# A change to a kernel

A Trainium2 kernel in Tile. Each change is traced through the code before it is run; then its result is given, and at the end why.

## The inputs

From the reference program:

~~~python
D_MODEL = 1024
BATCH = 1
SEQ = 2048
DEPTH = 1
CHUNK = 64
D_MIX = D_MODEL
D_ATT = D_MIX // 2
N_ATT_HEADS = 8
ATT_HEAD_DIM = D_ATT // N_ATT_HEADS
LEFT_CHUNKS = 8
BAND = (LEFT_CHUNKS + 1) * CHUNK
REL_CLIP = 128
D_GLA_V = D_MIX - D_ATT
N_GLA_HEADS = 4
D_GLA_K = D_GLA_V // 2
GLA_HEAD_K = D_GLA_K // N_GLA_HEADS
GLA_HEAD_V = D_GLA_V // N_GLA_HEADS
GLA_LOW_RANK = 16
GLA_TAU = 16.0
D_PLE = 256
LN_EPS = 1e-5
RMS_EPS = 1e-6
DEEPNORM_ALPHA = (2.0 * DEPTH) ** 0.25
DEEPNORM_BETA = (8.0 * DEPTH) ** -0.25
D_IN_PROJ = 4 * D_ATT + 2 * D_GLA_K + 2 * D_GLA_V + GLA_LOW_RANK
kernel_name = "hymba_chunked_attn_gla_deepnorm"
_first_inputs = setup_inputs
_narrow_inputs = setup_inputs
~~~

The reference program's inputs, by name, type and shape:

~~~text
x: float32 [1, 2048, 1024]
p: float32 [1, 1, 2048, 256]
ln_in_g: float32 [1024]
ln_in_b: float32 [1024]
w_in: float32 [1, 1024, 3600]
w_gla_gate: float32 [1, 16, 256]
b_gla_gate: float32 [1, 256]
rel_bias: float32 [1, 8, 257]
gla_norm_g: float32 [1, 4, 128]
w_out: float32 [1, 1024, 1024]
w_ple: float32 [1, 256, 1024]
w_ple_gate: float32 [1, 1024, 1024]
b_ple_gate: float32 [1, 1024]
ln_g: float32 [1, 1024]
ln_b: float32 [1, 1024]
~~~

## The kernel

This version passes the check below. Parts that the changes do not touch are left out, as marked.

~~~python
import heapq
from contextlib import ExitStack
import numpy as np
import concourse.bacc as bacc
import concourse.bass as bass
import concourse.tile as tile
from concourse import mybir
from concourse._compat import with_exitstack
from concourse.bass_utils import run_bass_kernel_spmd
import concourse._compat as _compat
def _quiet(msg, *args, **kwargs):
    kwargs.pop("level", None)
_compat.warn_once_per_call_stack = _quiet
_compat.log.warn_once_per_call_stack = _quiet
try:
    bass.log.warn_once_per_call_stack = _quiet
except Exception:
    pass
F32 = mybir.dt.float32
F32R = mybir.dt.float32r
I32 = mybir.dt.int32
AF = mybir.ActivationFunctionType
OP = mybir.AluOpType
AX = mybir.AxisListType
NEG = -1e30
ALPHA = 2.0 ** 0.25
NU = 61
DELAY = 1
LN_EPS = 1e-5
RMS_EPS = 1e-6
TAU_INV = 1.0 / 16.0
QSCALE = 0.125
@with_exitstack
def hymba_layer_kernel(
    ctx: ExitStack,
    tc: tile.TileContext,
    x: bass.AP,
    p: bass.AP,
    wi: bass.AP,
    wv: bass.AP,
    wo: bass.AP,
# ... lines 42 to 48 left out
):
    nc = tc.nc
    seq = x.shape[0]
    NSB = seq // 1024
    base = ctx.enter_context(tc.tile_pool(name="base", bufs=1))
    pool_w = ctx.enter_context(tc.tile_pool(name="pool_w", bufs=8))
    pool_r = ctx.enter_context(tc.tile_pool(name="pool_r", bufs=2))
    pool_u = ctx.enter_context(tc.tile_pool(name="pool_u", bufs=NU))
    pool_p = ctx.enter_context(tc.tile_pool(name="pool_p", bufs=5))
    pool_t = ctx.enter_context(tc.tile_pool(name="pool_t", bufs=4))
    small = ctx.enter_context(tc.tile_pool(name="small", bufs=4))
    dram = ctx.enter_context(tc.tile_pool(name="dram", bufs=1, space=bass.MemoryType.DRAM))
    pproj = ctx.enter_context(tc.tile_pool(name="pproj", bufs=2, space=bass.MemoryType.PSUM))
    ptp = ctx.enter_context(tc.tile_pool(name="ptp", bufs=1, space=bass.MemoryType.PSUM))
    def U(name, dt=F32):
        return pool_u.tile([128, 512], dt, name=name, tag="u")
# ... lines 65 to 67 left out
    sides = []
    def defer(n, fn, heap=pend):
        clock["n"] += 1
        heapq.heappush(heap, (clock["t"] + n, clock["n"], fn))
    def run_pend(limit, heap=pend):
        while heap and heap[0][0] <= limit:
            heapq.heappop(heap)[2]()
    def step(sd):
        try:
            w = next(sd["gen"])
            sd["due"] += (1 if w is None else w) * sd["scale"]
            sd["done"] += 1
            if sd["done"] == sd["limit"]:
                sd["over"] = True
        except StopIteration:
            sd["over"] = True
    def tick():
        clock["t"] += 1
        run_pend(clock["t"])
        run_pend(clock["t"], lazy)
        for sd in list(sides):
            while not sd["over"] and sd["due"] <= clock["t"]:
                step(sd)
    def set_side(gen, scale=1.0, delay=0.0, limit=None, carry=False):
        sides.append({"gen": gen, "scale": scale, "due": clock["t"] + 1 + delay, "done": 0,
                      "limit": limit, "over": False, "carry": carry})
    def end_sides(every=False):
        for sd in list(sides):
            while not sd["over"] and (every or not sd["carry"]):
                step(sd)
        sides[:] = [sd for sd in sides if not sd["over"]]
    def end_pend():
        run_pend(1 << 60)
    hT_hi = [[None, None] for _ in range(8)]
    hT_lo = [[None, None] for _ in range(8)]
    mix = [[None, None] for _ in range(8)]
    ident = base.tile([128, 128], F32, name="ident")
    anti = base.tile([128, 128], F32, name="anti")
    jp = U("jp", I32)[:, 0:128]
    nc.gpsimd.iota(jp, pattern=[[1, 128]], base=0, channel_multiplier=-1)
    nc.gpsimd.tensor_scalar(ident, jp, 0.0, None, op0=OP.is_equal)
    nc.vector.tensor_scalar(anti, jp, 0.0, None, op0=OP.is_lt)
    nc.vector.memset(anti[64:128, 0:64], 0.0)
    vecs = base.tile([128, 30], F32, name="vecs")
# ... lines 112 to 114 left out
    hbpg = base.tile([128, 8], F32, name="hbpg")
    nc.vector.tensor_scalar(hbpg, vecs[:, 16:24], 0.5, None, op0=OP.mult)
    nhalf = base.tile([128, 8], F32, name="nhalf")
    nc.vector.memset(nhalf, -0.5)
    state = [[base.tile([128, 128], F32, name=f"st{s}_{i}") for i in range(2)] for s in range(2)]
    for s in range(2):
        nc.vector.memset(state[s][0], 0.0)
    wgt = base.tile([128, 256], F32R, name="wgt")
    def copy_split(src, hi, lo, lo_eng):
        nc.vector.tensor_copy(hi, src)
        lo_eng.tensor_tensor(lo, src, hi.bitcast(F32), op=OP.subtract)
    def rstd_of(var, eps, n):
        v1 = small.tile([128, 4], F32, name="v1")
        nc.vector.tensor_scalar(v1[:, :n], var, eps, None, op0=OP.add)
        r = small.tile([128, 4], F32, name="rstd")
        nc.gpsimd.tensor_tensor(r[:, :n], v1[:, :n], nhalf[:, :n], op=OP.pow)
        return r
    def x_load(sb, g, blocks=range(4)):
        xs = []
        for b in blocks:
            t0 = sb * 1024 + g * 512 + b * 128
            xs.append([U("x"), U("x")])
            for hf in range(2):
                nc.sync.dma_start(xs[-1][hf], x[t0:t0 + 128, hf * 512:(hf + 1) * 512])
        return xs
    def pair_stat(sts):
        mv = small.tile([128, 2, 2], F32, name="bmv2")
        for b, st in enumerate(sts):
            nc.vector.bn_aggr(mv[:, b, :], st)
        return mv, rstd_of(mv[:, :, 1], LN_EPS, 2)
    def pair_nm(mv, r):
        nm = small.tile([128, 2], F32, name="nmr2")
        nc.vector.scalar_tensor_tensor(nm, mv[:, :, 0], -1.0, r[:, 0:2], op0=OP.mult, op1=OP.mult)
        return nm
    def x_stat(xs, blocks):
        sts = []
        for b in blocks:
            st = small.tile([128, 2, 6], F32, name="bst")
            for i, h in enumerate(xs[b]):
                nc.vector.bn_stats(st[:, i, :], h)
            sts.append(st)
            yield
        mr = pair_stat(sts)
        yield
        nm = pair_nm(*mr)
        yield mr[1], nm
    def x_half(t, r, nm, b, eng):
        if eng is nc.scalar:
            nc.scalar.activation(t, t, AF.Identity, bias=nm[:, b:b + 1], scale=r[:, b:b + 1])
        else:
            eng.tensor_scalar(t, t, r[:, b:b + 1], nm[:, b:b + 1], op0=OP.mult, op1=OP.add)
    def x_norm(xs, on_act=False):
        for b in range(4):
            st = small.tile([128, 2, 6], F32, name="bst")
            for i, h in enumerate(xs[b]):
                nc.vector.bn_stats(st[:, i, :], h)
            mv = small.tile([128, 2], F32, name="bmv")
# ... lines 172 to 174 left out
            if on_act:
                nm = small.tile([128, 1], F32, name="nmr")
# ... lines 177 to 184 left out
        c0 = blocks[0] * 128
# ... lines 186 to 199 left out
    order = []
    wt = {}
    def w_tile(pool, dt, i, name, tag="w"):
        n = order[i].shape[1] * order[i].shape[2]
        return pool.tile([128, 1088], dt, name=name, tag=tag)[:, 0:n].rearrange(
            "p (k c) -> p k c", c=order[i].shape[2])
    def w_load(i, pool=pool_r, tag="r"):
        if i >= len(order) or i in wt:
            return
        wt[i] = w_tile(pool, F32, i, "wraw", tag)
        nc.sync.dma_start(wt[i], order[i])
    def w_split(i, part=None):
        if i not in wt or isinstance(wt[i], tuple) and len(wt[i]) == 2:
            return
        if part != "lo":
            raw = wt[i]
            hi = w_tile(pool_w, F32R, i, "whi")
            if part == "act":
                nc.scalar.activation(hi, raw, AF.Copy)
            else:
                nc.vector.tensor_copy(hi, raw)
            wt[i] = (raw, hi, None)
        if part in (None, "lo"):
            raw, hi, _ = wt[i]
            lo = w_tile(pool_w, F32R, i, "wlo")
            nc.gpsimd.tensor_tensor(lo, raw, hi.bitcast(F32), op=OP.subtract)
            wt[i] = (hi, lo)
    def w_next(i):
        w_split(i)
        w_load(i + 2)
    def w_done(i):
        del wt[i]
        defer(DELAY, lambda: w_next(i + 4), lazy)
    def gemm(i, ks, c0, rhs, evac, last, cols=slice(0, 512), ps=None, lo_last=False):
        w_split(i)
        hi, lo = wt[i]
        if ps is None:
            ps = pproj.tile([128, 512], F32, name="proj")
        n = 3 * ks
        j = 0
        job = [[(k, hi, 0), (k, hi, 1), (k, lo, 0)] for k in range(ks)]
        if lo_last:
            job = [j[:2] for j in job] + [j[2:] for j in job]
        for k, l, m in sum(job, []):
            nc.tensor.matmul(ps[:, cols], lhsT=l[:, c0 + k, :], rhs=rhs(k)[m][:, cols],
                             start=(j == 0), stop=(j == n - 1))
            j += 1
            if j % 4 == 0:
                tick()
        if last:
            w_done(i)
        if evac:
            defer(1, lambda: evac(ps))
    def h_rhs(g):
        return lambda k: (hT_hi[k][g], hT_lo[k][g])
    AQ, AK, AV, AG, GQ, GK, GV, GG = 0, 4, 8, 12, 16, 18, 20, 24
    for sb in range(NSB):
        order += [wv[0], wv[1], wi[GQ], wi[GK]]
        order += [wi[GV + 2], wi[GV + 3], wi[GQ + 1], wi[GK + 1]]
        order += [wi[GG], wi[GG + 1]]
        for h in range(4):
            order += [wi[AK + h], wi[AV + h], wi[AQ + h], wi[AG + h]]
        order += [wi[GG + 2], wi[GG + 3]]
        order += [wo[s] for s in range(8)]
        for g in range(2):
            order += [wple[0], wple[1]] + [wpg[s] for s in range(8)]
    cur = [0]
    def take(n):
        c = cur[0]
        cur[0] += n
        return list(range(c, c + n))
    def load_rows():
        rows = []
        for i in range(2):
            for hf in range(2):
                t = pool_p.tile([128, 640], F32, name="rows", tag="p")
                nc.sync.dma_start(t[:, 0:512], bass.AP(
                    tensor=lnrow.tensor, offset=lnrow.offset + i * 1024 + hf * 512,
                    ap=[[0, 128], [1, 512]]))
                rows.append(t[:, 0:512])
        return rows
    def ln_store(sb, g, b, hf, y, rows, eng, mul=None):
        (mul or nc.vector).tensor_tensor(y, y, rows[hf], op=OP.mult)
        eng.tensor_tensor(y, y, rows[2 + hf], op=OP.add)
        ln_put(sb, g, b, hf, y)
    def ln_put(sb, g, b, hf, y):
        t0 = sb * 1024 + g * 512 + b * 128
        nc.sync.dma_start(out[t0:t0 + 128, hf * 512:(hf + 1) * 512], y)
    def ln_out(sb, g, rows, ys, pst):
        for b in range(4):
            st = small.tile([128, 2, 6], F32, name="bst")
# ... lines 291 to 299 left out
            mv = small.tile([128, 2], F32, name="bmv")
            nc.vector.bn_aggr(mv, st)
            nm = small.tile([128, 1], F32, name="nmu")
# ... lines 303 to 315 left out
    def ln_last(sb, g, rows, ys, pst):
        st = [small.tile([128, 8, 6], F32, name="bst8") for _ in range(4)]
        y = [[U("ysb"), U("ysb")] for _ in range(4)]
        pss = {}
        def part(b, ks, ps):
            c = lambda k: slice(k % 4 * 128, k % 4 * 128 + 128)
            for k in ks:
                nc.tensor.transpose(ps[:, c(k)], ys[k][:, b * 128:(b + 1) * 128], ident)
            for k in ks:
                nc.vector.bn_stats(st[b][:, k, :], ps[:, c(k)])
        sc = {}
        def scale(b0):
            mv, r = pair_stat(st[b0:b0 + 2])
            nm = pair_nm(mv, r)
            for b in range(2):
                sc[b0 + b] = mv[:, b, 0:1], r[:, b:b + 1], nm[:, b:b + 1]
        def fin(b, hf, eng, mul=None):
            src = pss[b] if hf else y[b][0]
            nc.scalar.activation(y[b][hf], src, AF.Identity, bias=sc[b][2], scale=sc[b][1])
            ln_store(sb, g, b, hf, y[b][hf], rows, eng, mul)
        def fin_v(b, hf):
            src = pss[b] if hf else y[b][0]
            t = y[b][hf]
            nc.vector.scalar_tensor_tensor(t, src, sc[b][0], rows[hf], op0=OP.subtract, op1=OP.mult)
            nc.vector.scalar_tensor_tensor(t, t, sc[b][1], rows[2 + hf], op0=OP.mult, op1=OP.add)
            ln_put(sb, g, b, hf, t)
        for b in range(4):
            ps = pst(0)
            part(b, range(4), ps)
            nc.scalar.activation(y[b][0], ps, AF.Copy)
            yield 3
        yield 2
# ... lines 348 to 356 left out
        yield 3
        fin(0, 1, nc.gpsimd)
        fin(0, 0, nc.gpsimd)
        yield 1
        for b in range(2, 4):
            pss[b] = pst(b - 2)
            part(b, range(4, 6), pss[b])
        fin(1, 0, nc.gpsimd, nc.gpsimd)
        yield 3.5
        fin(1, 1, nc.gpsimd)
        yield 2
        for b in range(2, 4):
            part(b, [6], pss[b])
        yield 100
        for b in range(2, 4):
            part(b, [7], pss[b])
        scale(2)
        for b in range(2, 4):
            fin_v(b, 1)
            fin(b, 0, nc.gpsimd)
    def silu_evac(ps, k, g, first):
        t = U("t")
        nc.scalar.activation(t, ps, AF.Tanh, scale=0.5)
        if first:
            mix[k][g] = U("mix")
            nc.vector.scalar_tensor_tensor(mix[k][g], t, 1.0, ps, op0=OP.add, op1=OP.mult)
        else:
            nc.vector.scalar_tensor_tensor(t, t, 1.0, ps, op0=OP.add, op1=OP.mult)
            nc.vector.scalar_tensor_tensor(mix[k][g], t, 0.5, mix[k][g], op0=OP.mult, op1=OP.mult)
    Fd = dram.tile([8, 128, 768], F32, name="relrows")
    khist = dram.tile([4, 2, 128, 512], F32, name="khist")
    vhist = dram.tile([4, 2, 128, 512], F32, name="vhist")
    def rel_load():
        ext = pool_t.tile([128, 6, 256], F32, name="ext", tag="t").rearrange("p a b -> p (a b)")[0:8, 0:768]
        nc.sync.dma_start(ext[:, 511:767], relr[:, 0:256])
        return ext
    def rel_rows(ext):
        nc.vector.memset(ext[:, 767:768], 0.0)
        nc.vector.tensor_copy(ext[:, 0:511], ext[:, 511:512].to_broadcast([8, 511]))
        nc.scalar.dma_start(Fd, ext[:, None, :].to_broadcast([8, 128, 768]))
    def gla_phase(sb):
        es = ExitStack()
        gps = es.enter_context(tc.tile_pool(name="glaps", bufs=1, space=bass.MemoryType.PSUM))
        glrT = [U("glrT", F32R), U("glrT", F32R)]
# ... lines 401 to 404 left out
        ps_tp = lambda: ptp.tile([128, 512], F32, name="tp")
        ps_kv = lambda: gps.tile([128, 512], F32, name="kvp")
        ins = {}
        def ev_q(u):
            def ev(ps):
                ins[u, "q"] = U("gq")
                nc.scalar.activation(ins[u, "q"], ps, AF.Copy, scale=QSCALE)
            return ev
        def ev_k(u):
            def ev(ps):
                ins[u, "k"] = U("gk")
                nc.scalar.activation(ins[u, "k"], ps, AF.Copy)
            return ev
        def gemm_v(i, u, b0, lo_last=False, last=False):
            g = u % 2
            w_split(i)
            w_split(i + 1)
            nw = max(256, order[i].shape[2])
            W = [wt[i + n] if nw > 256 else [t.rearrange("p (k a) c -> p k (a c)", a=2) for t in wt[i + n]]
                 for n in range(2)]
            if b0 == 0:
                ins[u, "v"] = [U("gv").rearrange("p (b c) -> p b c", c=256) for _ in range(2)]
                if nw > 256:
                    ins[u, "g"] = U("glr")
            j = 0
            for b in (b0, b0 + 1):
                if nw > 256 or b == b0:
                    ps = pproj.tile([128, 512], F32, name="proj")
                c0 = 0 if nw > 256 else b % 2 * 256
                job = [[(k, hT_hi, 0), (k, hT_lo, 0), (k, hT_hi, 1)] for k in range(8)]
                if lo_last:
                    job = [x[:2] for x in job] + [x[2:] for x in job]
                job = sum(job, [])
                for n, (k, h, m) in enumerate(job):
                    nc.tensor.matmul(ps[:, c0:c0 + nw], lhsT=h[k][g][:, b * 128:(b + 1) * 128],
                                     rhs=W[k // 4][m][:, k % 4, :], start=(n == 0), stop=(n == 23))
                    j += 1
                    if j % 8 == 0:
                        tick()
                if nw > 256:
                    defer(1, lambda ps=ps, b=b: ev_vg(ps, u, b))
            if last:
                w_done(i)
                w_done(i + 1)
            if nw == 256:
                v = ins[u, "v"][b0 // 2].rearrange("p b c -> p (b c)")
                defer(1, lambda: nc.scalar.activation(v, ps, AF.Copy))
        def ev_vg(ps, u, b):
            v, gl = ins[u, "v"][b // 2][:, b % 2, :], ins[u, "g"]
            nc.scalar.activation(v, ps[:, 0:256], AF.Copy)
            nc.scalar.activation(gl[:, b * 16:b * 16 + 16], ps[:, 256:272], AF.Copy)
            if b == 3:
                defer(3, lambda: ev_g(u % 2, gl))
        def ev_g(g, gl):
            p2 = ps_kv()
            for b in range(4):
                nc.tensor.transpose(p2[0:16, b * 128:(b + 1) * 128], gl[:, b * 16:b * 16 + 16], ident)
            hl = glrT[g]
            nc.scalar.activation(hl[0:16, :], p2[0:16, :], AF.Copy)
            nc.scalar.activation(hl[64:80, :], p2[0:16, :], AF.Copy)
            nc.vector.tensor_tensor(hl[32:48, :], p2[0:16, :], hl[0:16, :].bitcast(F32), op=OP.subtract)
        def state_split(s, i):
            for h in range(2):
                r, c = slice(64 * h, 64 * h + 64), slice(128 * h, 128 * h + 128)
                copy_split(state[s][i][r, :], sd[i][0][r, c], sd[i][1][r, c], nc.vector)
        def unit(s, g):
# ... lines 471 to 474 left out
            b3 = lambda t: t.rearrange("p (b t) -> p b t", b=4)
            def heads(dst, e, eng):
                for h in range(2):
                    r = slice(64 * h, 64 * h + 64)
                    eng.tensor_tensor(dst[r, :, h, :], b3(q)[r], b3(e)[r], op=OP.mult)
# ... lines 480 to 497 left out
            yield 1.5
            nc.scalar.activation(eL, L, AF.Exp, scale=TAU_INV)
            nc.scalar.activation(en, L, AF.Exp, scale=-TAU_INV)
            Le = c42(L)[:, :, :, 63]
            W = small.tile([128, 4, 2], F32, name="W")
            nc.vector.tensor_tensor(W[:, :, 0], Le[:, :, 0], Le[:, :, 1], op=OP.add)
            nc.vector.tensor_copy(W[:, :, 1], Le[:, :, 1])
            dA = small.tile([128, 4, 2], F32, name="dA")
            yield 1.2
            kn = pool_t.tile([128, 6, 256], F32, name="kn", tag="t").rearrange(
                "p a b -> p (a b)")[:, 0:768].rearrange("p (b a t) -> p b a t", b=4, a=3)
            nc.gpsimd.tensor_tensor(c42(kd), W[:, :, :, None].to_broadcast([128, 4, 2, 64]), c42(L),
                                    op=OP.subtract)
            nc.vector.tensor_tensor(kn[:, :, 1, :], Le[:, :, 0:1].to_broadcast([128, 4, 64]),
                                    c42(L)[:, :, 0, :], op=OP.subtract)
            nc.scalar.activation(dA[:, :, 0], W[:, :, 0], AF.Exp, scale=TAU_INV)
            nc.scalar.activation(dA[:, :, 1], Le[:, :, 0], AF.Exp, scale=TAU_INV)
            heads(qd[0], eL, nc.vector)
            nc.gpsimd.tensor_tensor(qf, q, eL, op=OP.mult)
            yield 1.5
            nc.scalar.activation(kn[:, :, 1, :], kn[:, :, 1, :], AF.Exp, scale=TAU_INV)
            nc.scalar.activation(kd, kd, AF.Exp, scale=TAU_INV)
            nc.vector.tensor_tensor(kn[:, :, 0:3:2, :], c42(k), c42(en), op=OP.mult)
            heads(qd[1], en, nc.gpsimd)
# ... lines 522 to 540 left out
            def scores(bp):
                C, N = [gps.tile([128, 2, 2, 128], F32, name=f"CN{i}") for i in range(2)]
# ... lines 543 to 550 left out
                C = C.rearrange("p b a (h t) -> p b a h t", h=2)
                for h in range(2):
                    A = att[bp][:, h]
# ... lines 554 to 556 left out
                    nc.vector.copy_predicated(A, antib, N[:, :, h, :])
            def mid(bp):
                for bb in range(2):
                    b = 2 * bp + bb
# ... lines 561 to 583 left out
            O = [gps.tile([128, 4, 128], F32, name=f"O{h}") for h in range(2)]
# ... lines 585 to 587 left out
        def tail(s, g, O):
# ... lines 589 to 593 left out
            for h in range(2):
                ss = small.tile([128, 4], F32, name="ss")
# ... lines 596 to 603 left out
            for h in range(2):
                p2 = gps.tile([128, 4, 128], F32, name=f"O{h}").rearrange("p a b -> p (a b)")
# ... lines 606 to 613 left out
        gg = take(2)
        def four(idx, s, g):
            u = 2 * s + g
            for b0 in (0, 2):
                gemm_v(idx[0], u, b0, last=(g == 1 and b0 == 2))
            gemm(idx[2], 8, 0, h_rhs(g), ev_q(u), g == 1)
            gemm(idx[3], 8, 0, h_rhs(g), ev_k(u), g == 1)
        def head(idx):
            names = ("O0", "O1", "tp")
            n = [0]
            def bank():
                n[0] += 1
                m = names[n[0] % 3]
                return ps_tp() if m == "tp" else gps.tile([128, 4, 128], F32, name=m).rearrange(
                    "p a b -> p (a b)")
            pss = [gps.tile([128, 4, 128], F32, name=f"CN{i}").rearrange("p a b -> p (a b)")
                    for i in range(2)]
            lo, hi = slice(0, 256), slice(256, 512)
            E = mybir.EngineType
# ... lines 633 to 684 left out
        def ps_any():
            turn[0] += 1
            return gps.tile([128, 4, 128], F32, name=("CN0", "CN1", "O0", "O1")[turn[0] % 4]).rearrange(
                "p a b -> p (a b)")
# ... lines 689 to 698 left out
        for i in range(2):
            t = pool_t.tile([128, 6, 256], F32, name="qd", tag="t").rearrange("p a b -> p (a b)")[:, 0:1024]
# ... lines 701 to 729 left out
        def close():
            end_sides(True)
            es.close()
        edge["close"] = close
    def attn_phase(sb):
        es = ExitStack()
        aps = None
        Q = {}
        K = {}
        V = {}
        def ev_q(pr, g):
            def ev(ps):
                qh = [U("qh", F32R), U("qh", F32R)]
                ql = [U("ql", F32R), U("ql", F32R)]
                for h in range(2):
                    r = slice(64 * h, 64 * h + 64)
                    for d in (h, 1 - h):
                        o = slice(64 * d, 64 * d + 64)
                        nc.scalar.activation(qh[h][o, :], ps[r, :], AF.Copy, scale=QSCALE)
                    for d in (h, 1 - h):
                        o = slice(64 * d, 64 * d + 64)
                        nc.vector.scalar_tensor_tensor(ql[h][o, :], ps[r, :], QSCALE,
                                                       qh[h][r, :].bitcast(F32),
                                                       op0=OP.mult, op1=OP.subtract)
                Q[pr, g] = qh, ql
            return ev
        def ev_k(pr, g):
            def ev(ps):
                for h in range(2):
                    K[pr, g, h] = t = U("k", F32R)
                    r = slice(64 * h, 64 * h + 64)
                    o = slice(64 - 64 * h, 128 - 64 * h)
                    nc.scalar.activation(t[r, :], ps[r, :], AF.Copy)
                    nc.vector.tensor_tensor(t[o, :], ps[r, :], t[r, :].bitcast(F32), op=OP.subtract)
                    if g == 1 and sb + 1 < NSB:
                        nc.sync.dma_start(khist[pr, h], t.bitcast(F32))
            return ev
        def ev_v(pr, g):
            def ev(ps):
                t = U("t")
                nc.scalar.activation(t, ps, AF.Copy)
                def tr():
                    p2 = ptp.tile([128, 512], F32, name="tp")
                    for b in range(4):
                        nc.tensor.transpose(p2[:, b * 128:(b + 1) * 128],
                                            t[:, b * 128:(b + 1) * 128], ident)
                    p4 = p2.rearrange("p (b h d) -> p b h d", b=4, h=2)
                    for h in range(2):
                        V[pr, g, h] = t2 = U("v", F32R)
                        v3 = t2.rearrange("p (b d) -> p b d", b=4)
                        nc.scalar.activation(v3[:, :, 0:64], p4[:, :, h, :], AF.Copy)
                        nc.vector.tensor_tensor(v3[:, :, 64:128], p4[:, :, h, :],
                                                v3[:, :, 0:64].bitcast(F32), op=OP.subtract)
                        if g == 1 and sb + 1 < NSB:
                            nc.sync.dma_start(vhist[pr, h], t2.bitcast(F32))
                defer(4, tr)
            return ev
        def hist(pr, h):
            if sb == 0:
                return
            for d, name, src in ((K, "k", khist), (V, "v", vhist)):
                d[pr, -1, h] = t = U(name, F32R)
                nc.sync.dma_start(t.bitcast(F32), src[pr, h])
        bias = {}
        def load_bias(pr, h):
            f = Fd[:]
            bias[pr, h] = t = pool_p.tile([128, 640], F32, name="bias", tag="p")
            nc.gpsimd.memset(t[64:128, 0:64], NEG)
            nc.gpsimd.memset(t[0:64, 576:640], NEG)
            for r0 in (0, 64):
                nc.sync.dma_start(t[r0:r0 + 64, r0:r0 + 576], bass.AP(
                    tensor=f.tensor, offset=f.offset + (2 * pr + h) * 128 * 768 + 127 + r0 * 768,
                    ap=[[767, 64], [1, 576]]))
        steps = [(pr, g, h, qp, a) for pr in range(4) for g in range(2) for h in range(2)
# ... lines 804 to 808 left out
        def blk(n):
            pr, g, h, qp, a = steps[n]
            i = sb * 8 + g * 4 + 2 * qp + a
            return i, min(i, 4) + 1
        def S(n):
            pr, g, h, qp, a = steps[n]
            qh, ql = Q[pr, g]
            i, nkb = blk(n)
            j = 2 * qp + a
            ncol = nkb * 128
            ps = aps.tile([128, 1024], F32, name="S")
            lq = qh[h][:, j * 128:(j + 1) * 128]
            r = slice(64 * h, 64 * h + 64)
            ll = ql[h][:, j * 128:(j + 1) * 128]
            n_cur = min(nkb, j + 1) * 128
            n_prev = ncol - n_cur
            parts = [(512, g, (j + 1) * 128 - n_cur, n_cur)]
            if n_prev:
                parts.insert(0, (512 - n_prev, g - 1, 512 - n_prev, n_prev))
            for d0, gi, c0, n1 in parts:
                kt = K[pr, gi, h]
                nc.tensor.matmul(ps[:, d0:d0 + n1], lhsT=lq, rhs=kt[:, c0:c0 + n1],
                                 start=True, stop=False)
                nc.tensor.matmul(ps[:, d0:d0 + n1], lhsT=ll, rhs=kt[:, c0:c0 + n1],
                                 start=False, stop=True)
            P = pool_p.tile([128, 640], F32, name="P", tag="p")
            s4 = small.tile([128, 4], F32, name="s4")
            nc.vector.tensor_tensor_reduce(P[:, :ncol], ps[:, 512 - n_prev:512 + n_cur],
                                           bias[pr, h][:, 640 - ncol:640], 1.0, -3e38,
                                           OP.add, OP.max, s4[:, 0:1])
            nc.vector.tensor_scalar(s4[:, 1:2], s4[:, 0:1], -1.0, None, op0=OP.mult)
            nc.scalar.activation(P[:, :ncol], P[:, :ncol], AF.Exp, bias=s4[:, 1:2], scale=1.0,
                                 accum_out=s4[:, 2:3])
            st[n] = (P, s4)
        def norm(n):
            ncol = blk(n)[1] * 128
            P, s4 = st[n]
            nc.vector.reciprocal(s4[:, 3:4], s4[:, 2:3])
            nc.gpsimd.tensor_scalar(P[:, :ncol], P[:, :ncol], s4[:, 3:4], 1.0,
                                    op0=OP.mult, op1=OP.mult)
        def T(n):
            a = steps[n][4]
            i, nkb = blk(n)
            P, _ = st.pop(n)
            if a == 0:
                pts[n // 2] = (pool_t.tile([128, 6, 256], F32R, name="PTh", tag="t"),
                               pool_t.tile([128, 6, 256], F32R, name="PTl", tag="t"))
            Th, Tl = pts[n // 2]
            k0 = max(0, i - a - 4)
            d = i - nkb + 1 - k0
            cs = slice(a * 128, (a + 1) * 128)
            for b0 in range(0, nkb, 3):
                nb = min(3, nkb - b0)
                ps = aps.tile([128, 3, 128], F32, name="PT", bufs=2)
                for b in range(nb):
                    nc.tensor.transpose(ps[:, b, :], P[:, (b0 + b) * 128:(b0 + b + 1) * 128], ident)
                ks = slice(d + b0, d + b0 + nb)
                nc.scalar.activation(Th[:, ks, cs], ps[:, :nb, :], AF.Copy)
                nc.vector.tensor_tensor(Tl[:, ks, cs], ps[:, :nb, :], Th[:, ks, cs].bitcast(F32),
                                        op=OP.subtract)
        def PV(n):
# ... lines 870 to 872 left out
            if qp == 0:
                pvs[pr, g, h] = aps.tile([128, 512], F32, name="PV")
# ... lines 875 to 878 left out
            for m, (T_, b) in enumerate(jobs):
                c0 = 128 if b == i + 1 else 0
                c1 = 128 if b == i - 4 else 256
                gi, kb = b // 4 - 2 * sb, b % 4
                nc.tensor.matmul(pv[:, qp * 256 + c0:qp * 256 + c1],
                                 lhsT=V[pr, gi, h][:, kb * 128:(kb + 1) * 128],
                                 rhs=T_[:, b - k0, c0:c1], start=(m == 0),
                                 stop=(m == len(jobs) - 1))
            if qp == 1:
                fold(pr, g, h)
        def fold(pr, g, h):
            pv = pvs.pop((pr, g, h))
            if h == 0:
                att[pr, g] = U("pvt")
            t = att[pr, g]
            r, o = slice(64 * h, 64 * h + 64), slice(64 - 64 * h, 128 - 64 * h)
            nc.scalar.activation(t[r, :], pv[o, :], AF.Copy)
            nc.vector.tensor_tensor(t[r, :], pv[r, :], t[r, :], op=OP.add)
            if h == 1:
                nc.vector.scalar_tensor_tensor(mix[pr][g], t, 0.5, mix[pr][g],
                                               op0=OP.mult, op1=OP.mult)
                del att[pr, g]
        def attn():
            N = len(steps)
            for n in range(N + 4):
                if 0 <= n - 1 < N:
                    norm(n - 1)
                if n < N:
                    pr, g, h, qp, a = steps[n]
                    if g == 1 and qp == 1 and a == 1 and pr < 3:
                        S(n)
                        load_bias(pr + 1, h)
                        hist(pr + 1, h)
                    else:
                        S(n)
                yield
                if n >= 4 and steps[n - 4][4] == 1:
                    PV(n - 4)
                if 0 <= n - 2 < N:
                    T(n - 2)
                yield 2
        run = attn()
        for pr in range(4):
            idx = take(4)
            for g in range(2):
                if pr == 0 and g == 0:
                    for h in range(2):
                        load_bias(0, h)
                        hist(0, h)
                else:
                    set_side(run, limit=16, delay=0.5, scale=0.97)
                gemm(idx[0], 8, 0, h_rhs(g), ev_k(pr, g), g == 1)
                gemm(idx[1], 8, 0, h_rhs(g), ev_v(pr, g), g == 1)
                gemm(idx[2], 8, 0, h_rhs(g), ev_q(pr, g), g == 1)
                gemm(idx[3], 8, 0, h_rhs(g),
                     lambda ps, pr=pr, g=g: silu_evac(ps, pr, g, True), g == 1)
                end_sides()
                end_pend()
                if aps is None:
                    edge.pop("close")()
                    aps = es.enter_context(tc.tile_pool(name="attnps", bufs=1, space=bass.MemoryType.PSUM))
        gg = take(2)
        set_side(run, scale=0.7, delay=1)
        for g in range(2):
            for n in range(2):
# ... lines 944 to 952 left out
    def mix_split(g):
        for k in (4, 5, 0, 1, 2, 3, 6, 7):
            mh[k][g] = U("mh", F32R)
            if g == 1 and k < 4:
                ml[k][g] = pool_p.tile([128, 640], F32R, name="mlp", tag="p")[:, 0:512]
            else:
                ml[k][g] = U("ml", F32R)
            copy_split(mix[k][g], mh[k][g], ml[k][g], nc.gpsimd if k % 2 else nc.vector)
            yield
    edge = {}
    def out_phase(sb):
        es = ExitStack()
        ops = es.enter_context(tc.tile_pool(name="outps", bufs=1, space=bass.MemoryType.PSUM))
        ps_tq = lambda: ops.tile([128, 512], F32, name="tq", bufs=3)
# ... lines 967 to 969 left out
        def p_T(g):
            big = lambda name, dt: pool_t.tile([128, 6, 256], dt, name=name, tag="t")
# ... lines 972 to 988 left out
        def ev_r(s, g):
            def ev(ps):
                t = U("t")
                nc.vector.scalar_tensor_tensor(t, hT_hi[s][g].bitcast(F32), ALPHA, ps,
                                               op0=OP.mult, op1=OP.add)
                nc.vector.scalar_tensor_tensor(t, hT_lo[s][g].bitcast(F32), ALPHA, t,
                                               op0=OP.mult, op1=OP.add)
                nc.scalar.activation(hT_hi[s][g], t, AF.Copy)
                nc.vector.tensor_tensor(hT_lo[s][g], t, hT_hi[s][g].bitcast(F32), op=OP.subtract)
            return ev
        def ev_ple(s):
            def ev(ps):
                ple[s] = U("ple")
                nc.scalar.activation(ple[s], ps, AF.Copy)
            return ev
        def r_sum(s, g):
            y = ys[g][s] = U("y")
            nc.gpsimd.tensor_tensor(y, hT_hi[s][g].bitcast(F32), hT_lo[s][g].bitcast(F32), op=OP.add)
        def ev_y(s, g, cols=slice(0, 512)):
            def ev(ps):
                t = U("t")[:, cols]
                nc.scalar.activation(t, ps[:, cols], AF.Tanh, scale=0.5, bias=hbpg[:, s:s + 1])
                nc.vector.scalar_tensor_tensor(t, t, 1.0, ple[s][:, cols], op0=OP.add, op1=OP.mult)
                if ys[g][s] is not None:
                    y = ys[g][s][:, cols]
                    nc.vector.scalar_tensor_tensor(y, t, 0.5, y, op0=OP.mult, op1=OP.add)
                    return
                y = ys[g][s] = U("y")
                nc.vector.scalar_tensor_tensor(y, t, 0.5, hT_hi[s][g].bitcast(F32),
                                               op0=OP.mult, op1=OP.add)
                nc.vector.tensor_tensor(y, y, hT_lo[s][g].bitcast(F32), op=OP.add)
            return ev
# ... lines 1021 to 1023 left out
        set_side(p_T(0), scale=3)
# ... lines 1025 to 1033 left out
        for g in range(2):
# ... lines 1035 to 1039 left out
                def side():
                    yield from p_T(1)
                    if nxt:
                        yield from x_norm(xs, True)
                set_side(side(), scale=3)
            else:
                rows = load_rows()
                def side():
                    if nxt:
                        yield from ln_T(0, xs, ps_tq)
                        edge["x"] = x_load(sb + 1, 1)
                    yield from ln_out(sb, 0, rows, ys[0], ps_tq)
                    if nxt:
                        yield from x_norm(edge["x"], True)
                set_side(side(), scale=1.0 if nxt else 1.1)
                if not nxt:
                    bank = lambda n: ptp.tile([128, 512], F32, name="tp") if n else ps_tq()
                    set_side(ln_last(sb, 1, rows, ys[1], bank), delay=32, carry=True)
            idx = take(8)
            whole = 8 if nxt or g == 0 else 4
            for s in range(whole):
                if whole < 8:
                    defer(3, lambda s=s: r_sum(4 + s, g))
                gemm(idx[s], 8, 0, h_rhs(g), ev_y(s, g), True)
            for hf in range(2):
                c = slice(hf * 256, hf * 256 + 256)
                for s in range(whole, 8):
                    gemm(idx[s], 8, 0, h_rhs(g), ev_y(s, g, c), hf == 1, c)
            end_pend()
            end_sides(True)
        es.close()
        edge["out"] = (sb, 1, rows, ys[1])
    nc.gpsimd.memset(wgt.bitcast(F32), 0.0)
    edge["x0"] = x_load(0, 0, range(0, 2))
    w_load(0)
# ... lines 1075 to 1082 left out
    gate = [wgr]
    edge["x"] = x_load(0, 1)
    for sb in range(NSB):
# ... lines 1086 to 1088 left out
            def side(ps_tp=ps_any):
                yield from ln_T(1, edge["x"], ps_tp)
                yield from ln_out(*edge["out"], ps_tp)
# ... lines 1092 to 1096 left out
_INS = ["x", "p", "wi", "wv", "wo", "wpg", "wple", "vec", "lnrow", "relr", "wgate"]
def _layout(ins):
    a = {n: np.asarray(v) for n, v in ins.items()}
    c = np.ascontiguousarray
    def slabs(w):
        k, n = w.shape
        return c(w.reshape(k // 128, 128, n // 128, 128).transpose(2, 1, 0, 3))
    w_in = a["w_in"][0]
    wi = slabs(w_in[:, :3584])
    wi[22:24] = w_in[:, 2816:3072].reshape(2, 4, 128, 256).transpose(0, 2, 1, 3).reshape(2, 128, 8, 128)
    col = lambda v: v.reshape(-1, 128).T
    wple = slabs(a["w_ple"][0])
    return {
        "x": c(a["x"][0]),
        "p": c(a["p"][0, 0]),
        "wi": wi,
        "wv": c(np.concatenate([w_in[:, 2560:2816], w_in[:, 3584:]], axis=1).reshape(2, 4, 128, 272)
                .transpose(0, 2, 1, 3)),
        "wo": slabs(a["w_out"][0]),
# ... lines 1116 to 1123 left out
def build(ins, body):
    nc = bacc.Bacc("TRN2", target_bir_lowering=False, num_devices=1)
    args = [nc.dram_tensor(f"in_{n}_dram", ins[n].shape, mybir.dt.from_np(ins[n].dtype),
                           kind="ExternalInput").ap() for n in _INS]
    seq = ins["x"].shape[0]
    o = nc.dram_tensor("out_0_dram", (seq, 1024), F32, kind="ExternalOutput").ap()
    with tile.TileContext(nc) as tc:
        body(tc, *args, o)
    nc.finalize()
    return nc
def kernel(**inputs):
    ins = _layout(inputs)
    nc = build(ins, hymba_layer_kernel)
    r = run_bass_kernel_spmd(nc, [{f"in_{n}_dram": ins[n] for n in _INS}], core_ids=[0])
    return r.results[0]["out_0_dram"].reshape(1, -1, 1024)
~~~

## The check

Each version is built for the chip and then run in the instruction-level simulator with its race detector on. The run must end, and the outputs must be finite and agree with the reference within bounds. A version can fail by a data race, a semaphore race, a deadlock, NaN or inf, wrong values, a read of memory that it has not written, or a refusal by the build. The simulator fills memory that was never written with NaN and refuses most reads of bytes that still belong to an earlier tile. Tile gives a tile its slot at its first write; tiles of one tag take their slots in the order in which the code first writes them, while other ready work may be reordered; a deadlock over slots is found when the kernel is built.

## Change 1, to the kernel above

~~~diff
--- before.py
+++ after.py
@@ -258,7 +258,7 @@
         order += [wi[GV + 2], wi[GV + 3], wi[GQ + 1], wi[GK + 1]]
         order += [wi[GG], wi[GG + 1]]
         for h in range(4):
-            order += [wi[AK + h], wi[AV + h], wi[AQ + h], wi[AG + h]]
+            order += [wi[AK + h]] + ([] if h % 2 else [wi[AV + h], wi[AV + h + 1]]) + [wi[AQ + h], wi[AG + h]]
         order += [wi[GG + 2], wi[GG + 3]]
         order += [wo[s] for s in range(8)]
         for g in range(2):
@@ -385,7 +385,7 @@
             nc.vector.scalar_tensor_tensor(mix[k][g], t, 0.5, mix[k][g], op0=OP.mult, op1=OP.mult)
     Fd = dram.tile([8, 128, 768], F32, name="relrows")
     khist = dram.tile([4, 2, 128, 512], F32, name="khist")
-    vhist = dram.tile([4, 2, 128, 512], F32, name="vhist")
+    vhist = dram.tile([4, 2, 2, 128, 512], F32, name="vhist")
     def rel_load():
         ext = pool_t.tile([128, 6, 256], F32, name="ext", tag="t").rearrange("p a b -> p (a b)")[0:8, 0:768]
         nc.sync.dma_start(ext[:, 511:767], relr[:, 0:256])
@@ -506,7 +506,7 @@
             yield 1.2
             kn = pool_t.tile([128, 6, 256], F32, name="kn", tag="t").rearrange(
                 "p a b -> p (a b)")[:, 0:768].rearrange("p (b a t) -> p b a t", b=4, a=3)
-            nc.gpsimd.tensor_tensor(c42(kd), W[:, :, :, None].to_broadcast([128, 4, 2, 64]), c42(L),
+            nc.vector.tensor_tensor(c42(kd), W[:, :, :, None].to_broadcast([128, 4, 2, 64]), c42(L),
                                     op=OP.subtract)
             nc.vector.tensor_tensor(kn[:, :, 1, :], Le[:, :, 0:1].to_broadcast([128, 4, 64]),
                                     c42(L)[:, :, 0, :], op=OP.subtract)
@@ -764,32 +764,46 @@
                     if g == 1 and sb + 1 < NSB:
                         nc.sync.dma_start(khist[pr, h], t.bitcast(F32))
             return ev
-        def ev_v(pr, g):
-            def ev(ps):
-                t = U("t")
-                nc.scalar.activation(t, ps, AF.Copy)
-                def tr():
-                    p2 = ptp.tile([128, 512], F32, name="tp")
-                    for b in range(4):
-                        nc.tensor.transpose(p2[:, b * 128:(b + 1) * 128],
-                                            t[:, b * 128:(b + 1) * 128], ident)
-                    p4 = p2.rearrange("p (b h d) -> p b h d", b=4, h=2)
-                    for h in range(2):
-                        V[pr, g, h] = t2 = U("v", F32R)
-                        v3 = t2.rearrange("p (b d) -> p b d", b=4)
-                        nc.scalar.activation(v3[:, :, 0:64], p4[:, :, h, :], AF.Copy)
-                        nc.vector.tensor_tensor(v3[:, :, 64:128], p4[:, :, h, :],
-                                                v3[:, :, 0:64].bitcast(F32), op=OP.subtract)
-                        if g == 1 and sb + 1 < NSB:
-                            nc.sync.dma_start(vhist[pr, h], t2.bitcast(F32))
-                defer(4, tr)
-            return ev
+        def gemm_v(i, pr, g, last):
+            w_split(i)
+            w_split(i + 1)
+            W = [[t.rearrange("p (k a) c -> p k (a c)", a=2) for t in wt[i + n]] for n in range(2)]
+            for bp in range(2):
+                ps = pproj.tile([128, 512], F32, name="proj")
+                for bb in range(2):
+                    c = slice((2 * bp + bb) * 128, (2 * bp + bb) * 128 + 128)
+                    for k in range(8):
+                        for n, (h, m) in enumerate(((hT_hi, 0), (hT_lo, 0), (hT_hi, 1))):
+                            nc.tensor.matmul(ps[:, bb * 256:bb * 256 + 256], lhsT=h[k][g][:, c],
+                                             rhs=W[k // 4][m][:, k % 4, :],
+                                             start=(k == 0 and n == 0), stop=(k == 7 and n == 2))
+                        if k % 3 == 2 or k == 7:
+                            tick()
+                defer(1, lambda ps=ps, bp=bp: ev_v(ps, pr, g, bp))
+            if last:
+                w_done(i)
+                w_done(i + 1)
+        def ev_v(ps, pr, g, bp):
+            p5 = ps.rearrange("p (b e h d) -> p b e h d", b=2, e=2, h=2)
+            for e in range(2):
+                t = U("v", F32R)
+                t4 = t.rearrange("p (b h d) -> p b h d", b=2, h=2)
+                nc.scalar.activation(t4[:, :, :, 0:64], p5[:, :, e], AF.Copy)
+                nc.vector.tensor_tensor(t4[:, :, :, 64:128], p5[:, :, e],
+                                        t4[:, :, :, 0:64].bitcast(F32), op=OP.subtract)
+                if e == 0:
+                    V[pr, g, bp] = t
+                if e or g and sb + 1 < NSB:
+                    nc.sync.dma_start(vhist[pr + e, g, bp], t.bitcast(F32))
+        def v_load(pr, g, bp):
+            V[pr, g, bp] = t = U("v", F32R)
+            nc.sync.dma_start(t.bitcast(F32), vhist[pr, g % 2, bp])
         def hist(pr, h):
             if sb == 0:
                 return
-            for d, name, src in ((K, "k", khist), (V, "v", vhist)):
-                d[pr, -1, h] = t = U(name, F32R)
-                nc.sync.dma_start(t.bitcast(F32), src[pr, h])
+            K[pr, -1, h] = t = U("k", F32R)
+            nc.sync.dma_start(t.bitcast(F32), khist[pr, h])
+            v_load(pr, -1, h)
         bias = {}
         def load_bias(pr, h):
             f = Fd[:]
@@ -881,7 +895,7 @@
                 c1 = 128 if b == i - 4 else 256
                 gi, kb = b // 4 - 2 * sb, b % 4
                 nc.tensor.matmul(pv[:, qp * 256 + c0:qp * 256 + c1],
-                                 lhsT=V[pr, gi, h][:, kb * 128:(kb + 1) * 128],
+                                 lhsT=V[pr, gi, kb // 2][:, kb % 2 * 256 + h * 128:kb % 2 * 256 + h * 128 + 128],
                                  rhs=T_[:, b - k0, c0:c1], start=(m == 0),
                                  stop=(m == len(jobs) - 1))
             if qp == 1:
@@ -919,18 +933,23 @@
                 yield 2
         run = attn()
         for pr in range(4):
-            idx = take(4)
+            odd = pr % 2
+            idx = take(3 if odd else 5)
             for g in range(2):
                 if pr == 0 and g == 0:
                     for h in range(2):
                         load_bias(0, h)
                         hist(0, h)
                 else:
-                    set_side(run, limit=16, delay=0.5, scale=0.97)
+                    set_side(run, limit=16, delay=0.5, scale=0.72 if odd else 1.2)
+                if odd:
+                    for bp in range(2):
+                        v_load(pr, g, bp)
                 gemm(idx[0], 8, 0, h_rhs(g), ev_k(pr, g), g == 1)
-                gemm(idx[1], 8, 0, h_rhs(g), ev_v(pr, g), g == 1)
-                gemm(idx[2], 8, 0, h_rhs(g), ev_q(pr, g), g == 1)
-                gemm(idx[3], 8, 0, h_rhs(g),
+                if not odd:
+                    gemm_v(idx[1], pr, g, g == 1)
+                gemm(idx[-2], 8, 0, h_rhs(g), ev_q(pr, g), g == 1)
+                gemm(idx[-1], 8, 0, h_rhs(g),
                      lambda ps, pr=pr, g=g: silu_evac(ps, pr, g, True), g == 1)
                 end_sides()
                 end_pend()
@@ -1103,7 +1122,8 @@
         return c(w.reshape(k // 128, 128, n // 128, 128).transpose(2, 1, 0, 3))
     w_in = a["w_in"][0]
     wi = slabs(w_in[:, :3584])
-    wi[22:24] = w_in[:, 2816:3072].reshape(2, 4, 128, 256).transpose(0, 2, 1, 3).reshape(2, 128, 8, 128)
+    for i, c0 in ((8, 1024), (10, 1280), (22, 2816)):
+        wi[i:i + 2] = w_in[:, c0:c0 + 256].reshape(2, 4, 128, 256).transpose(0, 2, 1, 3).reshape(2, 128, 8, 128)
     col = lambda v: v.reshape(-1, 128).T
     wple = slabs(a["w_ple"][0])
     return {
~~~

### Trace

1. Hunks in the diff's order.
   - `order`: the attention weights become AK, AV, AV+1, AQ, AG for even h and AK, AQ, AG for odd h. This touches the `wt` indices, pool_w tag "w" and pool_r tag "r".
   - `vhist`: a DRAM tile that grows from `[4, 2, 128, 512]` to `[4, 2, 2, 128, 512]`.
   - `kd` subtraction: moves from GpSimd to the Vector engine, all operands in SBUF.
   - `ev_v` is replaced by `gemm_v`, `ev_v` and `v_load`: "proj" PSUM tiles, U tiles named "v", and `vhist[pr + e, g, bp]`. The "t" tile and the "tp" transposes of `ev_v` go.
   - `hist`: the V part goes through `v_load(pr, -1, h)`.
   - `PV`: lhsT is indexed `V[pr, gi, kb // 2]` with a 128-column slice.
   - Main loop: `take(3 if odd else 5)`, new side scales, V loads for odd pr.
   - `_layout`: wi[8:10] and wi[10:12] are repacked as wi[22:24] already was.

2. Weight order against `take`. For one sb the order starts with 4 + 4 + 2 = 10 entries before attention. Attention pr=0 takes 10..14: 10 = AK, 11 = AV, 12 = AV+1, 13 = AQ, 14 = AG. pr=1 takes 15..17. Per pair of pr this is 5 + 3 = 8, the same as the former 4 + 4, so later indices agree. `idx[-2]` and `idx[-1]` are AQ and AG in both cases. AV + h for h = 0 and 2 gives wi[8], wi[9] and wi[10], wi[11], the slabs repacked from columns 1024 and 1280. The indices agree.

3. Layout of the V weight. A slab is [128, 8, 128]; `"p (k a) c -> p k (a c)"` with a=2 gives [128, 4, 256]. The repacked pair holds k-blocks 0..3 and 4..7 of 256 columns, and the code reads `W[k // 4][m][:, k % 4, :]`. The product is [128 tokens, 256 columns], and `"p (b e h d)"` with 2·2·2·64 = 512 splits it into pair member e, head h and d. The values land as PV expects: `kb // 2` picks bp, and `kb % 2 * 256 + h * 128` picks the block and head, 64 hi columns followed by 64 lo columns. The slice is 128 wide. This closes.

4. PSUM accumulation in `gemm_v`. Two groups share one bank, columns 0..255 and 256..511. The second group's `start` clears the written bits of the whole bank. The Trainium skill's PSUM page states that only bits are cleared, not data, and the first group has received its last matmul (`k == 7 and n == 2`) before the second begins. No open group is harmed.

5. How many split weights are alive in the even iteration? `w_split` allocates one `whi` and one `wlo`, both through `w_tile(pool_w, ...)` with tag "w". The pool has `bufs=8`, room for four split weights. Slots are returned only after the last use of a weight, and g=1 uses each weight again: `w_done` runs under `last`, which is `g == 1` in every attention call. Before the change, four weights were held across both g, exactly 8 tiles. Now five are held, 10 tiles. The question is whether the fifth must exist before the first is released.

6. First trips by hand, sb=0. `w_done(8)` defers `w_next(12)`, which splits 12 and loads 14. `w_done(9)` defers `w_next(13)`, which splits 13 and loads 15. Entries 10..13 therefore fill the slots as 2, 4, 6 and 8 of 8, once the earlier weights have gone. At pr=0, g=0 the calls are:
   - `gemm(idx[0])` on 10, not last;
   - `gemm_v(idx[1])` on 11 and 12, not last;
   - `gemm(idx[-2])` on 13, not last;
   - `gemm(idx[-1])` on 14, whose first line is `w_split(i)`.

   `wt[14]` is the raw tile only, since `w_next(14)` comes from `w_done(10)`, which has not been called. So `w_split(14)` makes tiles nine and ten of tag "w" here. No Python KeyError arises, since 14 was loaded by `w_next(12)`.

7. Can a slot come free? Every one of the eight tiles is read again in code order after this point: 10 by the g=1 K gemm, 11 and 12 by the g=1 V product, 13 by the g=1 Q gemm. The earliest release is weight 10, after the last matmul of the g=1 K gemm. Could the scheduler pull that gemm ahead of the stuck one? It has its own `ps = pproj.tile([128, 512], F32, name="proj")`, and tiles of one tag are first written in code order. The "proj" tile of the g=0 AG gemm precedes it, and its first write is a matmul with lhsT from `whi` of 14. That `whi` has no slot. So:
   - `whi` of 14 waits for weight 10's release;
   - weight 10's release waits for the g=1 K matmuls;
   - those matmuls wait for "proj" of g=0 AG to be first written;
   - that write waits for `whi` of 14.

   The cycle is closed and no side work takes part in breaking it: at pr=0, g=0 no attention side is set, and the GLA sides hold no "w" tiles. Partly left-out functions do not release weights 10..13 either, as those have g=1 readers in printed lines. A second pproj buffer does not help, because the constraint is order and not count.

8. The pool_u slots. For odd pr the V tiles are taken at the top of the iteration rather than after the V gemm, and the e=1 tiles live only until their store. Where the live count passes 61, the remaining S and PV work of the earlier (pr, g) needs no new U slot until its next `fold`, so it can run and free Q, K and V. No cycle is shown from the printed lines.

9. The history in DRAM. In sb=1, `gemm_v` at pr=0, g=1 with e=1 stores `vhist[1, 1, bp]`, since `if e or g and sb + 1 < NSB` is true for e alone. `hist(1, h)` is called from `attn` at the steps of (0, 1), which run during pr=1, g=0. It reads `vhist[1, 1, h]` after that store has been issued. The history of sb=0 has then been overwritten, so tokens 1024..1535 would use V of tokens 1536..2047 for pr=1; pr=3 is hit in the same way. That is a second fault, of wrong values, behind the first.

10. The moved `kd` subtraction: the Vector engine has `W`, `L` and `kd` in SBUF, full 128 partitions, all starting at partition 0, so the quadrants match. It is legal.

11. Weighing. Two faults stand. The overwritten `vhist` rows would give finite wrong values, but only in a run. The five held weights against four pairs of "w" slots close a cycle at the first attention iteration of sb=0 on every schedule that keeps first writes of a tag in order, and the build is where slot deadlocks are found. The forecast is a deadlock at the build, at the split of AG for pr=0, g=0.

Verdict before the run: it deadlocks (chance of passing: 3 in 100).

### Result

The version deadlocked.

~~~text
DeadlockException: Deadlock detected!
Tile whi_2294 (needed by I-2295, InstTensorCopy from kernel.py::220) is waiting for a slot of tag 'w' of pool 'pool_w' (bufs=8); all of that tag's slots are held by whi_1678, whi_1777, whi_1916, whi_2095, wlo_1680, wlo_1779, wlo_1918, wlo_2097.
Tile wraw_2404 (needed by I-2405, InstDMACopy from kernel.py::210) is waiting for a slot of tag 'r' of pool 'pool_r' (bufs=2); all of that tag's slots are held by wraw_1920, wraw_2099.
Tile PV_2773 (needed by I-2774, InstMatmult from kernel.py::897) is waiting for a slot of tag 'PV' (without tag= or offset=, a tile's tag is its name) of pool 'attnps' (bufs=1); all of that tag's slots are held by PV_2594.
If the tiles on a line above must be live at the same time, raise bufs= for their tag or give some of them another tag.
  line 1156, in kernel: nc = build(ins, hymba_layer_kernel)
  line 1150, in build: with tile.TileContext(nc) as tc:
~~~

## Trying a fix

Steps 5 to 7 found it: `whi_2294` is entry 14, and the eight holders `whi_1678` to `wlo_2097` are entries 10 to 13. AG must follow the release of entry 10. Step 9's `vhist` overwrite needs rows per `sb`; early odd V loads risk NU=61.

~~~diff
--- before.py
+++ after.py
@@ -386,5 +386,5 @@
     Fd = dram.tile([8, 128, 768], F32, name="relrows")
     khist = dram.tile([4, 2, 128, 512], F32, name="khist")
-    vhist = dram.tile([4, 2, 2, 128, 512], F32, name="vhist")
+    vhist = dram.tile([8, 2, 2, 128, 512], F32, name="vhist")
     def rel_load():
         ext = pool_t.tile([128, 6, 256], F32, name="ext", tag="t").rearrange("p a b -> p (a b)")[0:8, 0:768]
@@ -795,8 +795,8 @@
                     V[pr, g, bp] = t
                 if e or g and sb + 1 < NSB:
-                    nc.sync.dma_start(vhist[pr + e, g, bp], t.bitcast(F32))
+                    nc.sync.dma_start(vhist[4 * (sb % 2) + pr + e, g, bp], t.bitcast(F32))
         def v_load(pr, g, bp):
             V[pr, g, bp] = t = U("v", F32R)
-            nc.sync.dma_start(t.bitcast(F32), vhist[pr, g % 2, bp])
+            nc.sync.dma_start(t.bitcast(F32), vhist[4 * ((sb + g // 2) % 2) + pr, g % 2, bp])
         def hist(pr, h):
             if sb == 0:
@@ -943,14 +943,15 @@
                 else:
                     set_side(run, limit=16, delay=0.5, scale=0.72 if odd else 1.2)
-                if odd:
-                    for bp in range(2):
-                        v_load(pr, g, bp)
                 gemm(idx[0], 8, 0, h_rhs(g), ev_k(pr, g), g == 1)
                 if not odd:
                     gemm_v(idx[1], pr, g, g == 1)
                 gemm(idx[-2], 8, 0, h_rhs(g), ev_q(pr, g), g == 1)
-                gemm(idx[-1], 8, 0, h_rhs(g),
-                     lambda ps, pr=pr, g=g: silu_evac(ps, pr, g, True), g == 1)
+                for ga in (g,) if odd else range(2 * g):
+                    gemm(idx[-1], 8, 0, h_rhs(ga),
+                         lambda ps, pr=pr, ga=ga: silu_evac(ps, pr, ga, True), ga == 1)
                 end_sides()
+                if odd:
+                    for bp in range(2):
+                        v_load(pr, g, bp)
                 end_pend()
                 if aps is None:
~~~

Even pairs run both AG products at g=1, after entry 10 is released, so four split weights suffice and mix[pr][0] still precedes its fold. History reads the other half of `vhist`. The risk is pool_u: with V tiles shared by both heads, the count before the fold of (2, 1) in sb=1 is likely exactly 61, hT included. Loading odd V after `end_sides()` keeps two tiles out of that count. It should pass, narrowly. Chance of passing: 77 in 100.

The patched version passed the check.

The pass confirms the order of the AG products; the patched version was not run on a chip. It cures the fault and moves the AG work of the even g=0 segments into g=1. "AG must follow the release of entry 10" is too strong: releasing 11 and 12 early would also free slots. Rows per `sb` are not the only cure for the `vhist` overwrite either: reading the old row before the new store would do as well. No run tested the `vhist` rows or the moved `v_load` alone; the count of 61 rests on left-out lines, as for `hT`.

## Why change 1 failed

The deciding rule is the stated one: tiles of one tag are first written in code order. A second "proj" buffer therefore cannot let the g=1 K gemm pass the g=0 AG gemm. Before the change the four weights of `take(4)` held exactly 8 tiles of tag "w", so no split waited for a release that comes after it in the code.

The second fault has its own rule: a carried row must be read before the next `sb` writes it, or lie elsewhere. The old V history passed from `sb` to `sb` in the same row, but its store at (pr, 1) came after `hist(pr, h)`. The change stores row `pr + e` one pr earlier.

On a chip. The build stops while the instructions are being ordered, so no program exists and nothing reaches a chip.

The trace in hindsight. Steps 5 to 7 decided it and hold.

Step 8 is false where it says "needs no new U slot until its next `fold`". For sb=1, `attn` calls `hist(pr + 1, h)` at g=1, qp=1, a=1, which takes two U tiles, "k" and "v", before that head's fold.

Step 10 rested on left-out lines for the shapes of `kd` and `L`, and step 7's "GLA sides hold no "w" tiles" on partly left-out code.

Step 9's second fault is right by the code, but no run showed it: the build stopped first, and the patched version already keeps the V rows of the two `sb` apart.

To carry over. When a regrouping makes one more operand stay live across a repeated pass, count the live tiles against `bufs`, and check whether the first release lies behind work that itself needs the missing slot, here through the order of the first writes of another tag. When it moves a store of carried data earlier, check that the last reader of the old data still comes first, or that the new data lies elsewhere.
